# Attention value product with stacked high/low halves in both mixers, and whole-chunk accumulating DMAs for more weight splits

A Trainium2 kernel in Tile, reviewed for correctness before it was run.

## The reference

~~~python
import jax, jax.numpy as jnp
from jax import lax
import numpy as np
D_MODEL = 1024
BATCH = 1
SEQ = 256
DEPTH = 2
A_HEADS = 8
A_HEAD_DIM = 64
A_PATTERNS = ((128, 1), (512, 4), (2048, 16))
A_WIDTH = A_HEADS * A_HEAD_DIM
B_GROUPS = 4
B_GROUP_DIM = 128
B_CHUNK = 128
B_WIDTH = B_GROUPS * B_GROUP_DIM
C_HEADS = 16
C_HEAD_DIM = 64
C_WIDTH = C_HEADS * C_HEAD_DIM
C_BLOCK = 256
C_TOPK = 3
C_QCHUNK = 32
D_FF = 2816
EPS = 1e-6
AB_IN_WIDTH = 3 * A_WIDTH + 2 * B_WIDTH
AB_MIX_WIDTH = A_WIDTH + B_WIDTH
N_EVEN = (DEPTH + 1) // 2
N_ODD = DEPTH // 2
kernel_name = 'hybrid_dilated_gmlp_moba_macaron'
def rms_norm(x, g):
    xf = x.astype(jnp.float32)
    y = xf * lax.rsqrt(jnp.mean(xf * xf, axis=-1, keepdims=True) + EPS)
    return (y * g.astype(jnp.float32)).astype(x.dtype)
def swiglu(x, w_gate, w_up, w_down):
    return (jax.nn.silu(x @ w_gate) * (x @ w_up)) @ w_down
def to_heads(t, n_heads, head_dim):
    b, s, _ = t.shape
    return t.reshape(b, s, n_heads, head_dim).transpose(0, 2, 1, 3)
def from_heads(t):
    b, h, s, hd = t.shape
    return t.transpose(0, 2, 1, 3).reshape(b, s, h * hd)
def dilated_window_attention(q, k, v, window, dilation):
    b, h, s, hd = q.shape
    w = window // dilation
    span = w * dilation
    sp = -(-s // span) * span
    nb = sp // span
    def to_sub(t):
        t = jnp.pad(t, ((0, 0), (0, 0), (0, sp - s), (0, 0)))
        t = t.reshape(b, h, sp // dilation, dilation, hd)
        t = jnp.swapaxes(t, 2, 3)
        return t.reshape(b, h, dilation, nb, w, hd)
    def with_prev(t):
        prev = jnp.pad(t[:, :, :, :-1], ((0, 0), (0, 0), (0, 0), (1, 0), (0, 0), (0, 0)))
        return jnp.concatenate([prev, t], axis=-2)
    qb = to_sub(q)
    kk = with_prev(to_sub(k))
    vv = with_prev(to_sub(v))
    scores = jnp.einsum('bhrnqd,bhrnkd->bhrnqk', qb, kk).astype(jnp.float32) * (hd ** -0.5)
    qi = jnp.arange(w)[:, None]
    kj = jnp.arange(2 * w)[None, :] - w
    dist = qi - kj
    band = (dist >= 0) & (dist <= w)
    has_prev = (jnp.arange(nb)[:, None, None] > 0) | (kj >= 0)[None]
    mask = band[None] & has_prev
    scores = jnp.where(mask, scores, -jnp.inf)
    m = jnp.max(scores, axis=-1, keepdims=True)
    p = jnp.exp(scores - m)
    l = jnp.sum(p, axis=-1, keepdims=True)
    out = jnp.einsum('bhrnqk,bhrnkd->bhrnqd', (p / l).astype(v.dtype), vv)
    lse = (m + jnp.log(l))[..., 0]
    def from_sub(t):
        rest = t.shape[5:]
        t = t.reshape((b, h, dilation, sp // dilation) + rest)
        t = jnp.swapaxes(t, 2, 3).reshape((b, h, sp) + rest)
        return t[:, :, :s]
    return from_sub(out), from_sub(lse)
def mixture_of_dilations(q, k, v):
    outs, lses = [], []
    for window, dilation in A_PATTERNS:
        o, lse = dilated_window_attention(q, k, v, window, dilation)
        outs.append(o.astype(jnp.float32))
        lses.append(lse)
    wts = jax.nn.softmax(jnp.stack(lses, axis=0), axis=0)
    return jnp.sum(wts[..., None] * jnp.stack(outs, axis=0), axis=0).astype(q.dtype)
def chunked_spatial_gating(u, v, v_norm_g, w_s, b_s):
    b, s, g, c = u.shape
    u = jax.nn.gelu(u)
    v = rms_norm(jax.nn.gelu(v), v_norm_g)
    sp = -(-s // B_CHUNK) * B_CHUNK
    v = jnp.pad(v, ((0, 0), (0, sp - s), (0, 0), (0, 0))).reshape(b, sp // B_CHUNK, B_CHUNK, g, c)
    causal = jnp.tril(jnp.ones((B_CHUNK, B_CHUNK), dtype=bool))
    ws = jnp.where(causal[None], w_s, jnp.zeros_like(w_s))
    mixed = jnp.einsum('gpq,bnqgc->bnpgc', ws, v) + jnp.swapaxes(b_s, 0, 1)[None, None, :, :, None]
    mixed = mixed.reshape(b, sp, g, c)[:, :s]
    return (u * mixed).reshape(b, s, g * c)
def ab_mixer(x, w_in, v_norm, w_s, b_s, w_out):
    z = x @ w_in
    qa, ka, va, ub, vb = jnp.split(
        z, [A_WIDTH, 2 * A_WIDTH, 3 * A_WIDTH, 3 * A_WIDTH + B_WIDTH], axis=-1)
    b, s, _ = x.shape
    a_out = mixture_of_dilations(to_heads(qa, A_HEADS, A_HEAD_DIM),
                                 to_heads(ka, A_HEADS, A_HEAD_DIM),
                                 to_heads(va, A_HEADS, A_HEAD_DIM))
    a_out = from_heads(a_out)
    b_out = chunked_spatial_gating(ub.reshape(b, s, B_GROUPS, B_GROUP_DIM),
                                   vb.reshape(b, s, B_GROUPS, B_GROUP_DIM),
                                   v_norm, w_s, b_s)
    return jnp.concatenate([a_out, b_out], axis=-1) @ w_out
def moba_attention(q, k, v):
    b, h, s, hd = q.shape
    sp = -(-s // C_BLOCK) * C_BLOCK
    pad = ((0, 0), (0, 0), (0, sp - s), (0, 0))
    q, k, v = jnp.pad(q, pad), jnp.pad(k, pad), jnp.pad(v, pad)
    nb = sp // C_BLOCK
    topk = min(C_TOPK, nb)
    kb = k.reshape(b, h, nb, C_BLOCK, hd)
    vb = v.reshape(b, h, nb, C_BLOCK, hd)
    k_mean = jnp.mean(kb.astype(jnp.float32), axis=3).astype(k.dtype)
    scale = hd ** -0.5
    n_chunks = sp // C_QCHUNK
    qc = jnp.moveaxis(q.reshape(b, h, n_chunks, C_QCHUNK, hd), 2, 0)
    bi = jnp.arange(b)[:, None, None, None]
    hi = jnp.arange(h)[None, :, None, None]
    block_ids = jnp.arange(nb)
    def one_chunk(args):
        c, qq = args
        start = c * C_QCHUNK
        own = start // C_BLOCK
        qpos = start + jnp.arange(C_QCHUNK)
        gate = jnp.einsum('bhqd,bhnd->bhqn', qq, k_mean).astype(jnp.float32)
        gate = jnp.where(block_ids < own, gate, -jnp.inf)
        _, idx = lax.top_k(gate, topk)
        valid = idx < own
        k_sel = kb[bi, hi, idx]
        v_sel = vb[bi, hi, idx]
        s_sel = jnp.einsum('bhqd,bhqtkd->bhqtk', qq, k_sel).astype(jnp.float32) * scale
        s_sel = jnp.where(valid[..., None], s_sel, -jnp.inf).reshape(b, h, C_QCHUNK, topk * C_BLOCK)
        k_own = lax.dynamic_index_in_dim(kb, own, axis=2, keepdims=False)
        v_own = lax.dynamic_index_in_dim(vb, own, axis=2, keepdims=False)
        s_own = jnp.einsum('bhqd,bhkd->bhqk', qq, k_own).astype(jnp.float32) * scale
        kpos = own * C_BLOCK + jnp.arange(C_BLOCK)
        s_own = jnp.where(kpos[None, :] <= qpos[:, None], s_own, -jnp.inf)
        p = jax.nn.softmax(jnp.concatenate([s_sel, s_own], axis=-1), axis=-1).astype(v.dtype)
        p_sel = p[..., :topk * C_BLOCK].reshape(b, h, C_QCHUNK, topk, C_BLOCK)
        p_own = p[..., topk * C_BLOCK:]
        return (jnp.einsum('bhqtk,bhqtkd->bhqd', p_sel, v_sel)
                + jnp.einsum('bhqk,bhkd->bhqd', p_own, v_own))
    out = lax.map(one_chunk, (jnp.arange(n_chunks), qc))
    out = jnp.moveaxis(out, 0, 2).reshape(b, h, sp, hd)
    return out[:, :, :s]
def c_mixer(x, w_in, w_out):
    q, k, v = jnp.split(x @ w_in, 3, axis=-1)
    o = moba_attention(to_heads(q, C_HEADS, C_HEAD_DIM),
                       to_heads(k, C_HEADS, C_HEAD_DIM),
                       to_heads(v, C_HEADS, C_HEAD_DIM))
    return from_heads(o) @ w_out
def setup_inputs(seed: int = 0) -> dict:
    key = jax.random.key(seed)
    ks = jax.random.split(key, 18)
    f32 = jnp.float32
    def nrm(k, shape, scale):
        return jax.random.normal(k, shape, f32) * scale
    def gain(k, shape):
        return 1.0 + 0.02 * jax.random.normal(k, shape, f32)
    return {
        'x': nrm(ks[0], (BATCH, SEQ, D_MODEL), 1.0),
        'ffn1_norm': gain(ks[1], (DEPTH, D_MODEL)),
        'ffn1_w_gate': nrm(ks[2], (DEPTH, D_MODEL, D_FF), D_MODEL ** -0.5),
        'ffn1_w_up': nrm(ks[3], (DEPTH, D_MODEL, D_FF), D_MODEL ** -0.5),
        'ffn1_w_down': nrm(ks[4], (DEPTH, D_FF, D_MODEL), D_FF ** -0.5),
        'mix_norm': gain(ks[5], (DEPTH, D_MODEL)),
        'ffn2_norm': gain(ks[6], (DEPTH, D_MODEL)),
        'ffn2_w_gate': nrm(ks[7], (DEPTH, D_MODEL, D_FF), D_MODEL ** -0.5),
        'ffn2_w_up': nrm(ks[8], (DEPTH, D_MODEL, D_FF), D_MODEL ** -0.5),
        'ffn2_w_down': nrm(ks[9], (DEPTH, D_FF, D_MODEL), D_FF ** -0.5),
        'ab_w_in': nrm(ks[10], (N_EVEN, D_MODEL, AB_IN_WIDTH), D_MODEL ** -0.5),
        'ab_v_norm': gain(ks[11], (N_EVEN, B_GROUPS, B_GROUP_DIM)),
        'ab_w_spatial': nrm(ks[12], (N_EVEN, B_GROUPS, B_CHUNK, B_CHUNK), B_CHUNK ** -0.5),
        'ab_b_spatial': gain(ks[13], (N_EVEN, B_GROUPS, B_CHUNK)),
        'ab_w_out': nrm(ks[14], (N_EVEN, AB_MIX_WIDTH, D_MODEL), AB_MIX_WIDTH ** -0.5),
        'c_w_in': nrm(ks[15], (N_ODD, D_MODEL, 3 * C_WIDTH), D_MODEL ** -0.5),
        'c_w_out': nrm(ks[16], (N_ODD, C_WIDTH, D_MODEL), C_WIDTH ** -0.5),
        'final_norm': gain(ks[17], (D_MODEL,)),
    }
def reference(x, ffn1_norm, ffn1_w_gate, ffn1_w_up, ffn1_w_down, mix_norm,
              ffn2_norm, ffn2_w_gate, ffn2_w_up, ffn2_w_down,
              ab_w_in, ab_v_norm, ab_w_spatial, ab_b_spatial, ab_w_out,
              c_w_in, c_w_out, final_norm):
    h = x
    for layer in range(DEPTH):
        h = h + 0.5 * swiglu(rms_norm(h, ffn1_norm[layer]),
                             ffn1_w_gate[layer], ffn1_w_up[layer], ffn1_w_down[layer])
        hn = rms_norm(h, mix_norm[layer])
        if layer % 2 == 0:
            i = layer // 2
            h = h + ab_mixer(hn, ab_w_in[i], ab_v_norm[i], ab_w_spatial[i],
                             ab_b_spatial[i], ab_w_out[i])
        else:
            i = layer // 2
            h = h + c_mixer(hn, c_w_in[i], c_w_out[i])
        h = h + 0.5 * swiglu(rms_norm(h, ffn2_norm[layer]),
                             ffn2_w_gate[layer], ffn2_w_up[layer], ffn2_w_down[layer])
    return rms_norm(h, final_norm)
_drawn_inputs = setup_inputs
def setup_inputs(seed=0):
    import zlib
    import numpy as np
    out = dict(_drawn_inputs(seed))
    spreads = {}
    factors = {'ffn1_norm': 4.632,
     'mix_norm': 3.743,
     'ffn2_norm': 5.67,
     'ab_v_norm': 8.0,
     'ab_b_spatial': 6.852,
     'final_norm': 2.871}
    for name, (base, spread) in spreads.items():
        noise = np.random.default_rng([zlib.crc32(name.encode()), seed]).standard_normal(out[name].shape)
        drawn = base * np.exp(spread * noise) if base else spread * noise
        out[name] = __import__('jax').numpy.asarray(drawn.astype(out[name].dtype))
    for name, factor in factors.items():
        out[name] = (out[name] * factor).astype(out[name].dtype)
    return out
~~~

## The kernel before

This version passed the check below.

Parts that the change does not touch are left out, as marked.

~~~python
import math
from contextlib import ExitStack
import numpy as np
import concourse.bass as bass
import concourse.tile as tile
from concourse import mybir
from concourse._compat import with_exitstack
F32 = mybir.dt.float32
F32R = mybir.dt.float32r
AF = mybir.ActivationFunctionType
ALU = mybir.AluOpType
S = 256
D = 1024
NT = S // 128
KD = D // 128
FF = 2816
FT = FF // 128
EPS = 1e-6
HD = 64
SCALE = HD ** -0.5
CH = 2048
XW = 16 + 2 * S
XFIRST = 16 + S
ROWS = np.arange(D).reshape(KD, 4, 32).transpose(1, 0, 2).ravel()
PATTERNS = ((128, 1), (512, 4), (2048, 16))
RAW, SPL = 3, 4
HEAT = 8
LINE, SHIFT = 64, 16
EDGE, GAP = 56, 240
RESET, RESHIFT = 3, 52
DOWN = ((0, 8), (8, 8), (16, 6))
MIX1, MIX2 = (4, 5, 6, 7, 0, 1, 2, 3), (0, 1, 2, 3, 4, 5, 6, 7)
def weight_chunks():
    chunks = []
    def add(m, r, n, c0, c1, shift=0, cuts=(), reset=0, summed=False):
        chunks.append((m[:-1], m[-1], r, n, c0, c1, shift, cuts, reset, summed))
    def cols(m, c0, w, cuts=(), reset=0):
        n = CH // w
        for k in range(0, KD, n):
            add(m, k * 128, n, c0, c0 + w, SHIFT if w == 256 else 0, cuts, reset)
    def ffn(name, layer, last=False, again=(2, 3)):
        first = len(chunks)
        for c in range(0, FF, 256):
            if len(chunks) == 0:
                for k in (0, 4):
                    add((f"{name}_w_gate", f"{name}_w_up", layer), k * 128, 4, c, c + 256, SHIFT,
                        (1, 2, 3) if k else (0.5, 1, 2, 3))
                continue
            for m in ("gate", "up"):
                n = len(chunks)
                cuts = (6,) if first == 0 and n in again else ()
                cols((f"{name}_w_{m}", layer), c, 256, cuts, RESET if n - first in again else 0)
        wd = (f"{name}_w_down", layer)
        if last:
            for k in range(0, FT, 2):
                add(wd, k * 128, 2, 0, D)
            return
        for c in range(0, D, 256):
            for k, n in DOWN:
                add(wd, k * 128, n, c, c + 256, SHIFT)
    def mix(m, order, summed=False):
        for k in order[:4:2]:
            add(m, k * 128, 2, 0, D, SHIFT)
        for c in (0, 512):
            add(m, order[4] * 128, 4, c, c + 512, SHIFT, summed=summed and c == 0)
    ffn("ffn1", 0, again=(2,))
    wab = ("ab_w_in", 0)
    cols(wab, 0, 256)
    cols(wab, 512, 256, reset=RESET)
    cols(wab, 1024, 512)
    cols(wab, 2048, 512)
    for c, n in ((1536, RESET), (1792, 0), (256, RESET), (768, RESET)):
        cols(wab, c, 256, reset=n)
    mix(("ab_w_out", 0), MIX1)
    ffn("ffn2", 0, again=(2,))
    ffn("ffn1", 1, again=())
    wc = ("c_w_in", 0)
    for c in range(4):
        cols(wc, c * 256, 256, reset=RESET if c % 2 else 0)
        cols(wc, 1024 + c * 256, 256, reset=0 if c else RESET)
        if c % 2 == 0:
            cols(wc, 2048 + c * 256, 512)
    mix(("c_w_out", 0), MIX2, True)
    ffn("ffn2", 1, True, again=(2,))
    return chunks
def loads_of(j):
    return 4 if j < 2 else 2 if j < 4 else 1
class Halves:
    def __init__(self, *parts):
# ... lines 90 to 92 left out
class Stream:
    def __init__(self, nc, pools, weights):
        self.nc, (self.raw_pool, self.hi_pool, self.lo_pool) = nc, pools
        self.weights = weights
        self.specs, self.raws, self.parts = [], {}, {}
        self.loaded = self.split = self.done = self.next = 0
        self.held = False
        self.begun = None
    def add(self, nk, w, shift, cuts, reset, summed):
        cuts = (*(cuts or (() if reset else (nk / 2,))), nk)
        self.specs.append((nk, w, loads_of(len(self.specs)), shift, cuts, reset, summed))
    def load_one(self, between=lambda i: None):
        j = self.loaded
        nk, w, loads, *_ = self.specs[j]
        raw = self.raw_pool.tile([128, CH], F32, name="raw")
        n = nk * w // loads
# ... lines 109 to 125 left out
    def split_parts(self):
        j = self.split
        nc = self.nc
        nk, w, _, shift, cuts, reset, summed = self.specs[j]
        raw = self.raws.pop(j)
        his, los = (p.tile([128, CH + LINE], F32R, name=m) for p, m in ((self.hi_pool, "whi"), (self.lo_pool, "wlo")))
        h = w // 2
        far = nk * w - reset * h + RESHIFT // LINE * LINE + RESHIFT
        def at(k):
            return int(k * w) - reset * h + shift
        def part(t, k):
            if k >= reset:
                return t[:, at(k) : at(k) + w]
            return Halves(*(t[:, a : a + h] for a in (far + k * h, shift + k * h)))
        self.parts[j] = tuple([part(t, k) for k in range(nk)] for t in (his, los))
        def split(a, r):
            n = r.free_size()
            hi, lo = his[:, a : a + n], los[:, a : a + n]
            if len(r.shape) == 3:
                hi, lo = (t.rearrange("p (k c) -> p k c", k=reset) for t in (hi, lo))
            nc.scalar.activation(hi, r, AF.Copy)
            if summed:
                nc.scalar.activation(lo, r, AF.Copy, scale=-1.0)
                src = self.weights[j, : 128 * nk * w].rearrange("(p c) -> p c", p=128)
                c0 = a - shift
                nc.gpsimd.dma_start(lo, src[:, c0 : c0 + n], accum_op=ALU.add)
            else:
                nc.vector.tensor_sub(lo, r, hi.bitcast(F32))
        if reset:
            r = raw[:, : reset * w].rearrange("p (k c) -> p k c", k=reset)
            split(far, r[:, :, :h])
            split(shift, r[:, :, h:])
        k0 = reset
        for k1 in cuts:
            split(at(k0), raw[:, int(k0 * w) : int(k1 * w)])
            k0 = k1
            yield
        self.split += 1
    def pump(self):
        n = len(self.specs)
        while True:
            if self.loaded < n and self.loaded - RAW < self.split:
                self.load_one()
            elif not self.held and self.split < self.loaded and self.split - SPL < self.done:
                self.split_one()
            else:
                break
    def hold(self):
        self.held = True
    def release(self, tc, behind, one=False):
        with ExitStack() as s:
            for b in behind:
# ... lines 178 to 194 left out
def trunk(ctx: ExitStack, tc: tile.TileContext, a, out):
    nc = tc.nc
    cp = ctx.enter_context(tc.tile_pool(name="cp", bufs=1))
    wk = ctx.enter_context(tc.tile_pool(name="wk", bufs=2))
    xp = ctx.enter_context(tc.tile_pool(name="xp", bufs=1))
    raw_pool = ctx.enter_context(tc.tile_pool(name="rawp", bufs=RAW, side="right"))
    ctx.enter_context(tc.tile_pool(name="edge", bufs=1, side="right")).tile([128, EDGE], F32, name="edge")
    hi_pool = ctx.enter_context(tc.tile_pool(name="hip", bufs=SPL, side="right"))
    lo_pool = ctx.enter_context(tc.tile_pool(name="lop", bufs=SPL, side="right"))
    ps = ctx.enter_context(tc.tile_pool(name="ps", bufs=8, space=bass.MemoryType.PSUM))
    dram = ctx.enter_context(tc.tile_pool(name="dram", bufs=1, space=bass.MemoryType.DRAM))
    def bank():
        return ps.tile([128, 512], F32, name="bank")
    st = Stream(nc, (raw_pool, hi_pool, lo_pool), a["weights"])
    for ms, _, _, n, c0, c1, *how in weight_chunks():
        st.add(n, len(ms) * (c1 - c0), *how)
    def rows(v, n):
        return bass.AP(tensor=v.tensor, offset=v.offset, ap=[[0, 128], [1, n]])
    gT = cp.tile([128, 5 * KD], F32, name="gT")
    half_neg = cp.tile([128, 8], F32, name="half_neg")
    ident = cp.tile([128, 128], F32, name="ident")
    ones = cp.tile([128, 128], F32, name="ones")
    nc.gpsimd.memset(ones, 1.0)
    nc.gpsimd.affine_select(ident, ones, pattern=[[1, 128]], compare_op=ALU.is_equal, fill=0.0,
                            base=0, channel_multiplier=-1)
    nc.gpsimd.memset(half_neg, -0.5)
    all_ones = cp.tile([128, 128], F32R, name="all_ones")
    X = cp.tile([128, KD // 2, XW], F32, name="x")
    def x2(i):
        return X[:, i, 16:].rearrange("p (k s) -> p k s", k=2)
    def x1(k):
        return X[:, k // 2, 16 + k % 2 * S : 16 + k % 2 * S + S]
    def mm3(p, sh, sl, mh, ml, start, stop):
        nc.tensor.matmul(p, sh, mh, start=start, stop=False)
        nc.tensor.matmul(p, sh, ml, start=False, stop=False)
        nc.tensor.matmul(p, sl, mh, start=False, stop=stop)
    def split(hi, lo, src):
        return nc.scalar.activation(hi, src, AF.Copy), nc.vector.tensor_sub(lo, src, hi.bitcast(F32))
    def rsqrt(y, m, n):
        nc.gpsimd.tensor_tensor(y, m, half_neg[:, :n], op=ALU.pow)
    xp.tile([128, GAP], F32, name="gap")
    xT, norm = {}, {}
    def both(t):
        return t.rearrange("p (j s) -> p j s", j=2)
    def twice(v):
        return v.unsqueeze(1).to_broadcast([128, 2, S])
    class Next:
        def __init__(self, phase):
            n, layer = ((0, 0), (1, 0), (2, 0), (0, 1), (1, 1), (2, 1))[phase]
            self.col = (n * 2 + layer - 1) * KD
            xT["h"] = xp.tile([128, KD, S], F32R, name="xTh")
            xT["l"] = xp.tile([128, KD, S], F32R, name="xTl")
            self.sq = []
        def gain(self, k):
            if self.col < 0:
                return X[:, k // 2, k % 2 : k % 2 + 1]
            return gT[:, self.col + k : self.col + k + 1]
        def hi(self, k, src):
            nc.scalar.activation(xT["h"][:, k], src, AF.Copy, scale=self.gain(k))
        def lo(self, k, src):
            return nc.vector.scalar_tensor_tensor(xT["l"][:, k], src, self.gain(k), xT["h"][:, k].bitcast(F32),
                                                  op0=ALU.mult, op1=ALU.subtract)
        def pair(self, i, p, row=None, pool=None, squares=None):
# ... lines 258 to 260 left out
            else:
                t = pool.tile([128, 2, S], F32, name="part")
# ... lines 263 to 271 left out
        def squares(self, i):
            q = wk.tile([128, 2, S], F32, name="sq" if i else "acc", bufs=1)
# ... lines 274 to 285 left out
        def sums(self):
# ... lines 287 to 290 left out
            m = wk.tile([128, NT], F32, name="ms")
            nc.vector.tensor_scalar(m, p[:, :NT], EPS, None, op0=ALU.add)
            self.root(m)
        def root(self, m):
            y = wk.tile([128, NT], F32, name="rstd")
            rsqrt(y, m, NT)
            norm["col"] = y
        def everywhere(self, h, l, m, r, y):
# ... lines 299 to 308 left out
            norm["row"] = wk.tile([128, S], F32, name="row", bufs=1)
            nc.vector.scalar_tensor_tensor(norm["row"], r, 1.5, y, op0=ALU.add, op1=ALU.mult)
            norm["half"] = wk.tile([128, S], F32, name="half", bufs=1)
            nc.scalar.activation(norm["half"], norm["row"], AF.Copy, scale=0.5)
        def spread(self):
            y = norm["col"]
            b = wk.tile([128, NT, 128], F32, name="wide", bufs=1)
            for t in range(NT):
                nc.scalar.activation(b[:, t], ones, AF.Copy, scale=y[:, t : t + 1])
            p = bank()
            nc.tensor.transpose(p[:, :128], b[:, 0], ident)
            nc.tensor.matmul(p[:, 128:S], b[:, 1], ident, start=True, stop=True)
            norm["row"] = wk.tile([128, S], F32, name="row", bufs=1)
            nc.scalar.activation(norm["row"], p[:, :S], AF.Copy)
            norm["half"] = wk.tile([128, S], F32, name="half", bufs=1)
            nc.scalar.activation(norm["half"], p[:, :S], AF.Copy, scale=0.5)
    nxt = None
    def rowwise(p, t, kk, w, k):
        ts = slice(t * 128, (t + 1) * 128)
        h, l = xT["h"][:, kk, ts], xT["l"][:, kk, ts]
        mm3(p, h, l, w[0][k], w[1][k], kk == 0, kk == KD - 1)
    def colwise(p, w, groups=((0, range(KD)), (1, range(KD)))):
        n = 0
        for j, ks in groups:
            cs = slice(j * 128, (j + 1) * 128)
            for k in ks:
                mm3(p[:, j * S : (j + 1) * S], w[0][k][:, cs], w[1][k][:, cs], xT["h"][:, k], xT["l"][:, k],
                    n == 0, n == 2 * KD - 1)
                n += 1
    TURNS = tuple((j, ks) for ks in (range(4), range(4, 6), range(6, 8)) for j in range(2))
    LATE = ((0, range(6)), (1, range(6)), (0, range(6, 8)), (1, range(6, 8)))
    def project(mix, order, phase, after):
        nonlocal nxt
        mh, ml = (m.rearrange("p k t c -> p k (t c)") for m in mix)
        banks = [bank() for _ in range(4)]
        def part(d, w, i, c, k, first, last):
            mm3(banks[d // 2][:, d % 2 * S : (d % 2 + 1) * S], w[0][i][:, c : c + 128], w[1][i][:, c : c + 128],
                mh[:, k], ml[:, k], first and d % 2 == 0, last and d % 2 == 1)
        for i, k in enumerate(order[:4]):
            if i % 2 == 0:
                w = st.take()
            for d in range(KD):
                part(d, w, i % 2, d * 128, k, i == 0, False)
            if i % 2 == 1:
                st.free()
# ... lines 354 to 356 left out
        def second(i, ds):
            for d in ds:
                part(d, ws[d // 4], i, d % 4 * 128, order[4 + i], False, i == 3)
        for i in range(3):
            second(i, range(4))
# ... lines 362 to 378 left out
    def begin(fp):
        nonlocal nxt
        def load_x(queue, i, c0=0, c1=XW):
            at = 128 * (i * XW + c0)
            queue.dma_start(X[:, i, c0:c1], a["x"][at : at + 128 * (c1 - c0)].rearrange("(p c) -> p c", p=128))
# ... lines 384 to 387 left out
        warm = fp.tile([128, 128], F32, name="warm")
        nc.vector.memset(warm, 0.0)
        nc.scalar.activation(fp.tile([128, 1], F32, name="first"), warm[:, :1], AF.Copy)
# ... lines 391 to 430 left out
    def ffn(phase):
        nonlocal nxt
        with tc.tile_pool(name="fp", bufs=1) as fp:
            hT = [fp.tile([128, FT, S], F32R, name=n) for n in ("hTh", "hTl")]
            last = phase == 5
            parts = [fp.tile([128, S], F32R, name=n) for n in ("acch", "accl")]
            if last:
                fg = [fp.tile([128, D], F32, name=f"fg{i}") for i in range(3)]
                parts += [fg[1][:, i * S : (i + 1) * S] for i in range(3)]
                nc.scalar.dma_start(fg[0], rows(a["final_norm"], D))
                xr = [fp.tile([128, D], F32, name=f"xr{t}") for t in range(NT)]
                xn = [fp.tile([128, D], F32, name=f"xn{t}") for t in range(NT)]
            else:
                parts += [fp.tile([128, S], F32, name=n) for n in ("mean", "sqrt", "inverse")]
# ... lines 445 to 447 left out
            def turn_features():
                for t in range(NT):
# ... lines 450 to 453 left out
                    away = dram.tile([128, D], F32, name=f"away{t}")
# ... lines 455 to 459 left out
            def gated(k, pg, pu):
                g = fp.tile([128, 2, S], F32, name="gs", bufs=2)
                nc.vector.tensor_mul(g, both(pg), twice(norm["row"]))
                nc.scalar.activation(g, g, AF.Silu)
                hm = fp.tile([128, 2, S], F32, name="hm", bufs=2)
                nc.vector.tensor_mul(hm, g, both(pu))
                split(hT[0][:, k : k + 2], hT[1][:, k : k + 2], hm)
            late = {0: 4, 3: 2}.get(phase, 3)
            for n in range(FT):
                k, m = n - n % 2, n % 2
                if phase == n == 0:
                    with tc.manual_schedule():
                        ready += begin(fp)
                elif phase or n > 1:
                    p = bank()
                    w = st.take()
                    colwise(p, w, *(() if n else (TURNS,)))
                    st.free()
                    ready.append(p)
                if last and n == 1:
                    nxt.sums()
                if phase == 2 and n == 1:
                    nc.tensor.matmul(bank()[:, :1], ones, ones[:, :1], start=True, stop=True)
                if n == late - 1:
                    nxt.everywhere(*parts)
                if last and n == 6:
                    turn_back()
                if n == late:
                    for i in range(0, n, 2):
                        gated(i, *ready[i : i + 2])
                elif n > late and m == 1:
                    gated(k, *ready[-2:])
            if last:
                half = wk.tile([128, NT], F32, name="halfcol", bufs=1)
                nc.vector.tensor_scalar(half, norm["col"], 0.5, None, op0=ALU.mult)
                finish(hT, half, xr, xn, fg)
                return
            row = norm["half"]
            nxt = Next(phase + 1)
            for c in range(4):
                b = bank()
                for k0, n in DOWN:
                    w = st.take()
                    for kk in range(n):
                        k = k0 + kk
                        for j in range(2):
                            cs = slice(j * 128, (j + 1) * 128)
                            mm3(b[:, j * S : (j + 1) * S], w[0][kk][:, cs], w[1][kk][:, cs], hT[0][:, k], hT[1][:, k],
                                k == j == 0, k == FT - 1 and j == 1)
# ... lines 509 to 511 left out
    def finish(hT, half, xr, xn, fg):
# ... lines 513 to 533 left out
        ss = [wk.tile([128, 2], F32, name="ss") for _ in range(NT)]
        def add(t, sl, b):
            xs = xr[t][:, sl]
            nc.vector.scalar_tensor_tensor(xs, b, half[:, t : t + 1], xs, op0=ALU.mult, op1=ALU.add)
        def gained(t, sl):
            nc.vector.tensor_mul(fg[1 + t][:, sl], xr[t][:, sl], fg[0][:, sl])
        def square(t, sl, i):
            nc.scalar.activation(xn[t][:, sl], xr[t][:, sl], AF.Square, scale=1.0 / math.sqrt(D),
                                 accum_out=ss[t][:, i : i + 1])
        def total(t):
            m = wk.tile([128, 1], F32, name="mf")
            nc.vector.tensor_scalar(m, ss[t][:, 0:1], ss[t][:, 1:2], EPS, op0=ALU.add, op1=ALU.add)
            return m
        def final(t, m, cut):
            y = wk.tile([128, 1], F32, name="rf")
# ... lines 549 to 565 left out
        for q, (c0, c1) in enumerate(((0, 512), (512, 768), (768, D))):
            b = rest[:, :256] if q == 2 else banks[1, q]
            for i, k in enumerate(tail):
                w = [u[i % 2][:, c0:c1] for u in ws[i // 2]]
                mm3(b[:, : c1 - c0], *(v[:, k, 128:] for v in hT), *w, q == 2 and i == 0, k == FT - 1)
            sl = slice(c0, c1)
            if q == 0:
                add(1, sl, b)
                square(1, sl, 0)
                gained(1, sl)
            elif q == 1:
                add(1, slice(512, D), b)
                square(1, sl, 1)
                gained(1, sl)
                part_sum = total(1)
            else:
                add(1, sl, b[:, :256])
                m = wk.tile([128, 1], F32, name="mf")
                xs = xr[1][:, sl]
                nc.vector.tensor_tensor_reduce(xn[1][:, sl], xs, xs, 1.0 / D, part_sum, op0=ALU.mult, op1=ALU.add,
                                               accum_out=m)
                gained(1, sl)
                final(1, m, 384)
    def make_attention(mp, mask_cols, nheads, v, mix, rows=False):
        qs, ks, probs, pts, put_ks = {}, {}, {}, {}, {}
        pairs, flying = (4, 5) if rows else (2, 4)
        keys = [[mp.tile([128, 2, S], F32R, name=f"k{i}{j}") for j in range(2)] for i in range(pairs)]
        seconds = [] if rows else [mp.tile([128, 2 * S + LINE], F32R, name=f"ql{i}") for i in range(2)]
        for j in range(2):
            o = slice(64 - j * 64, 128 - j * 64)
            for pair in keys:
                nc.gpsimd.memset(pair[j][o, 1].bitcast(F32), 0.0)
            for t in seconds:
                nc.gpsimd.memset(t[o, SHIFT + j * S : SHIFT + (j + 1) * S].bitcast(F32), 0.0)
        mask = mp.tile([128, 384], F32, name="mask")
        nc.scalar.dma_start(mask, a["consts"][:, mask_cols])
        def scaled(bk):
            t = mp.tile([128, S], F32, name="qk", bufs=3)
            nc.vector.tensor_mul(t, bk[:, :S], norm["row"])
            return t
        def early(p):
            return rows or p < 2
        def sides(j):
            return slice(j * 64, j * 64 + 64), slice(64 - j * 64, 128 - j * 64)
        def put_q(p, bk):
            t = bk[:, :S] if rows else scaled(bk)
            qq = mp.tile([128, 2 * S + LINE], F32R, name="q", bufs=pairs)
            both_cs = [slice(SHIFT + j * S, SHIFT + (j + 1) * S) for j in range(2)]
            for j, cs in enumerate(both_cs):
                r, _ = sides(j)
                nc.scalar.activation(qq[r, cs], t[r, :], AF.Copy)
            for j, cs in enumerate(both_cs):
                q = qq[:, cs]
                r, o = sides(j)
                if early(p):
                    nc.vector.tensor_sub(q[o, :], t[r, :], q[r, :].bitcast(F32))
                    qs[2 * p + j] = q, None
                else:
                    ql = seconds[p - 2][:, cs]
                    nc.vector.tensor_sub(ql[r, :], t[r, :], q[r, :].bitcast(F32))
                    nc.gpsimd.tensor_copy(q[o, :], q[r, :].bitcast(F32))
                    qs[2 * p + j] = q, ql
        def put_k(p, bk):
# ... lines 629 to 640 left out
            if p == 1 or p == 3 and not rows:
                nc.scalar.activation(wk.tile([128, 2], F32, name="l")[:, :1], t[:, :1], AF.Exp, scale=0.0)
        def scores(h):
# ... lines 644 to 648 left out
            pr = mp.tile([128, 384], F32, name="pr", bufs=flying)
            nm = wk.tile([128, 2], F32, name="nm")
            l = wk.tile([128, 2], F32, name="l")
            if ql is None:
# ... lines 653 to 655 left out
                added = mp.tile([128, 128], F32, name="added", bufs=2)
# ... lines 657 to 663 left out
            else:
                added = mask[:, :128]
                for b in range(2):
                    bs = slice(b * 128, b * 128 + 128)
                    nc.tensor.matmul(sc[:, b * S : (b + 1) * S], q[:, bs], k[:, 0], start=True, stop=False)
                    nc.tensor.matmul(sc[:, b * S : (b + 1) * S], ql[:, bs], k[:, 0], start=False, stop=True)
            for b, (c0, n) in enumerate(((0, 128), (128, 256))):
                cs = slice(c0, c0 + n)
                nc.vector.tensor_tensor_reduce(pr[:, cs], sc[:, b * S : b * S + n], mask[:, cs] if b else added,
                                               norm["score"][:, b : b + 1] if rows else -SCALE, 3e38,
                                               op0=ALU.add, op1=ALU.min, accum_out=nm[:, b : b + 1])
                power = nc.scalar.activation(pr[:, cs], pr[:, cs], AF.Exp, bias=nm[:, b : b + 1], scale=-1.0,
                                             accum_out=l[:, b : b + 1])
            rl = wk.tile([128, 2], F32, name="rl")
            nc.vector.reciprocal(rl, l)
            for b, (c0, n) in enumerate(((0, 128), (128, 256))):
                cs = slice(c0, c0 + n)
                engine = nc.gpsimd if h < nheads - (4 if rows else 2) else nc.vector
                share = engine.tensor_scalar(pr[:, cs], pr[:, cs], rl[:, b : b + 1], None, op0=ALU.mult)
            probs[h] = pr
            return power, share
        def turn(h):
            p, j = divmod(h, 2)
            pr = probs.pop(h)
            tp = bank()
            for i in range(3):
                nc.tensor.transpose(tp[:, i * 128 : (i + 1) * 128], pr[:, i * 128 : (i + 1) * 128], ident)
            if j == 0:
                pts[p] = [mp.tile([128, 2, 384], F32R, name=n, bufs=2) for n in ("pth", "ptl")]
            return split(pts[p][0][:, j, :], pts[p][1][:, j, :], tp[:, :384])
        def weighted(p):
            o = bank().rearrange("p (j c) -> p j c", j=2)
            pth, ptl = pts.pop(p)
            vs = slice(p * 128, (p + 1) * 128)
            mm3(o, v[0][:, 0, vs], v[1][:, 0, vs], pth[:, :, :256], ptl[:, :, :256], True, False)
            mm3(o[:, :, 128:], v[0][:, 1, vs], v[1][:, 1, vs], pth[:, :, 256:], ptl[:, :, 256:], False, True)
            ms = [[m[j * 64 : j * 64 + 64, p] for m in mix] for j in range(2)]
            os = [o[j * 64 : j * 64 + 64, j, :].rearrange("p (t c) -> p t c", t=NT) for j in range(2)]
            for (hi, _), src in zip(ms, os):
                first = nc.scalar.activation(hi, src, AF.Copy)
            for (hi, lo), src in zip(ms, os):
                second = nc.vector.tensor_sub(lo, src, hi.bitcast(F32))
            return first, second
        return put_q, put_k, scores, turn, weighted, put_ks
    def mix_tiles(mp):
        return [mp.tile([128, KD, NT, 128], F32R, name=n) for n in ("mixh", "mixl")]
    def v_tiles(mp, n):
        return [mp.tile([128, NT, n], F32R, name=m) for m in ("vth", "vtl")]
    class Slots:
        def __init__(self):
            self.events, self.now = {}, 0
        def at(self, slots, f):
            for i, s in enumerate(slots):
                self.events.setdefault(s, []).append((f, i))
        def step(self, *_):
            for f, i in self.events.pop(self.now, []):
                f(i)
            self.now += 1
    def tile_of(p, w, j, ks=range(KD)):
        cs = slice(j * 128, (j + 1) * 128)
        for k in ks:
            mm3(p[:, :S], w[0][k][:, cs], w[1][k][:, cs], xT["h"][:, k], xT["l"][:, k], k == 0, k == KD - 1)
    def tiles(put, c, step):
        w = st.take()
        for j in range(2):
            p = bank()
            tile_of(p, w, j)
            put(2 * c + j, p)
            step()
        st.free()
    def first_tiles(put_q, put_k, step):
        ps4 = [bank() for _ in range(4)]
        w = st.take()
        for j, ks in LATE:
# ... lines 738 to 744 left out
        tile_of(ps4[2], w, 0)
        step()
        tile_of(ps4[3], w, 1, range(4, KD))
        step()
        nxt.spread()
        norm["score"] = wk.tile([128, NT], F32, name="score", bufs=1)
        nc.vector.tensor_scalar(norm["score"], norm["col"], -SCALE, None, op0=ALU.mult)
        for j in range(2):
            put_q(j, ps4[j])
            put_k(j, ps4[2 + j])
        st.free()
    def token_block(evict, step):
        pb = [bank(), bank()]
        for i in range(2):
            w = st.take()
            for t in range(NT):
                for k in range(4):
                    rowwise(pb[t], t, i * 4 + k, w, k)
                step()
            st.free()
        for t in range(NT):
            evict(t, pb[t])
    def put_v(v, t, p, c0=0):
        cs = slice(c0, c0 + 512)
        y = norm["col"][:, t : t + 1]
        nc.scalar.activation(v[0][:, t, cs], p, AF.Copy, scale=y)
        nc.vector.scalar_tensor_tensor(v[1][:, t, cs], p, y, v[0][:, t, cs].bitcast(F32),
                                       op0=ALU.mult, op1=ALU.subtract)
    def ab_mixer(phase):
        with tc.tile_pool(name="mp", bufs=1) as mp:
            mix = mix_tiles(mp)
            v = v_tiles(mp, 512)
            vn = mp.tile([128, NT, 512], F32, name="vn")
            uT = mp.tile([128, 4, S], F32, name="uT")
            put_q, put_k, scores, turn, weighted, _ = make_attention(mp, slice(0, 384), 8, v, mix)
            vgain = mp.tile([128, 512], F32, name="vgain")
            nc.scalar.dma_start(vgain, rows(a["ab_v_norm"][0], 512))
            wsT = mp.tile([128, 4, 128], F32, name="wsT")
            nc.scalar.dma_start(wsT, a["spatial"])
            nc.gpsimd.affine_select(wsT, wsT, pattern=[[0, 4], [1, 128]], compare_op=ALU.is_ge, fill=0.0,
                                    base=0, channel_multiplier=-1)
            sbias = mp.tile([128, 512], F32, name="sbias")
            nc.scalar.dma_start(sbias, rows(a["ab_b_spatial"][0], 512))
            def keep_g(t, p):
                g = mp.tile([128, 512], F32, name="gv")
                nc.scalar.activation(g, p, AF.Gelu_apprx_tanh, scale=norm["col"][:, t : t + 1])
                ss = wk.tile([128, 4], F32, name="ssg")
                for q in range(4):
                    nc.scalar.activation(vn[:, t, q * 128 : (q + 1) * 128], g[:, q * 128 : (q + 1) * 128], AF.Square,
                                         accum_out=ss[:, q : q + 1])
                m = wk.tile([128, 4], F32, name="msg")
                nc.vector.tensor_scalar(m, ss, 1.0 / 128, EPS, op0=ALU.mult, op1=ALU.add)
                y = wk.tile([128, 4], F32, name="rsg")
# ... lines 798 to 802 left out
            def mixing(g):
# ... lines 804 to 807 left out
                tmp = mp.tile([128, NT, 128], F32, name="tmp", bufs=2)
                pv = p[:, :S].rearrange("p (t c) -> p t c", t=NT)
                for t in range(NT):
                    nc.vector.tensor_add(tmp[:, t, :], pv[:, t, :], sbias[:, g * 128 : (g + 1) * 128])
                nc.vector.tensor_mul(tmp, tmp, uT[:, g, :].rearrange("p (t c) -> p t c", t=NT))
                hi, lo = (m[:, 4 + g] for m in mix)
                nc.scalar.activation(hi, tmp, AF.Copy)
                nc.gpsimd.tensor_sub(lo, tmp, hi.bitcast(F32))
            slots = Slots()
            slots.at((15, 16, 16, 17), mixing)
            slots.at((17,), lambda _: st.hold())
            slots.at((6, 7, 8, 9, 20), scores)
            slots.at((20,), lambda _: st.release(tc, scores(5), True))
            slots.at((21,), lambda _: scores(6))
            slots.at((21,), lambda _: scores(7))
            slots.at((10, 10, 12, 12, 22), turn)
            slots.at((22,), lambda _: st.release(tc, turn(5), True))
            slots.at((23,), lambda _: turn(6))
            slots.at((23,), lambda _: st.split_first(tc, turn(7)))
            slots.at((13, 14, 24), weighted)
            slots.at((25,), lambda _: st.release(tc, weighted(3)))
            def put_u(i, p):
                nc.vector.tensor_mul(uT[:, i, :], p[:, :S], norm["row"])
                nc.scalar.activation(uT[:, i, :], uT[:, i, :], AF.Gelu_apprx_tanh)
            step = slots.step
            first_tiles(put_q, put_k, step)
            token_block(lambda t, p: put_v(v, t, p), step)
            token_block(keep_g, step)
            for put, c in ((put_u, 0), (put_u, 1), (put_q, 1), (put_k, 1)):
                tiles(put, c, step)
            project(mix, MIX1, phase, step)
            assert not slots.events
    def c_mixer(phase):
        with tc.tile_pool(name="mp", bufs=1) as mp:
            mix = mix_tiles(mp)
            v = v_tiles(mp, D)
            put_q, put_k, scores, turn, weighted, put_ks = make_attention(mp, slice(384, 768), 16, v, mix, True)
            slots = Slots()
            slots.at((5, 6, 7, 8, 12, 13, 14, 16, 17, 18, 19, 20, 24, 24, 25), scores)
            slots.at((25,), lambda _: scores(15))
            slots.at((9, 9, 11, 11, 16, 16, 19, 19, 21, 21, 23), turn)
            slots.at((23,), lambda _: turn(11))
            slots.at((21,), lambda _: st.hold())
            slots.at((26, 26, 27), lambda i: turn(12 + i))
            slots.at((27,), lambda _: st.split_first(tc, turn(15)))
            slots.at((11, 13, 18, 21), weighted)
            slots.at((23,), lambda _: st.release(tc, [*weighted(4), *put_ks[7]], True))
            slots.at((25,), lambda _: weighted(5))
            slots.at((28,), lambda _: st.release(tc, weighted(6), True))
            slots.at((29,), lambda _: st.release(tc, weighted(7), True))
            step = slots.step
            for c in range(4):
                if c:
                    tiles(put_q, c, step)
                    tiles(put_k, c, step)
                else:
                    first_tiles(put_q, put_k, step)
                if c % 2 == 0:
                    token_block(lambda t, p: put_v(v, t, p, c * 256), step)
            project(mix, MIX2, phase, step)
            assert not slots.events
    ffn(0)
    ab_mixer(1)
    ffn(2)
    ffn(3)
    c_mixer(4)
    ffn(5)
def _constants():
# ... lines 876 to 879 left out
    for window, dilation in PATTERNS:
        count += (dist >= 0) & (dist % dilation == 0) & (dist <= window)
    with np.errstate(divide="ignore"):
        ma = np.where(count > 0, np.log(np.maximum(count, 1)) / SCALE, -1e30)
    mc = np.where(dist >= 0, 0.0, -1e30)
# ... lines 885 to 914 left out
def kernel(**inputs):
# ... lines 916 to 919 left out
    for name, v in _layout({n: np.asarray(v) for n, v in inputs.items()}).items():
        v = np.ascontiguousarray(v)
        arrays[f"in_{name}"] = v
        args[name] = nc.dram_tensor(f"in_{name}", v.shape, mybir.dt.from_np(v.dtype), kind="ExternalInput").ap()
    out = nc.dram_tensor("out", (1, S, D), F32, kind="ExternalOutput").ap()
# ... lines 925 to 931 left out
~~~

## The change

The change moves work off VectorE and TensorE in the two mixers. More weight chunks get their low part from a negated copy plus an accumulating DMA, issued once per chunk instead of once per piece. For the first head pairs, V is stored with each head's high and low halves side by side, so one stationary load covers both and three 256-column matmuls per head replace the wider set; the halves are then added across partitions. The warm-up matmul of phase 2 is pinned behind the preceding projection, and buffer counts and the hold point in the second mixer are adjusted to fit.

~~~diff
--- before.py
+++ after.py
@@ -33,12 +33,12 @@
 def weight_chunks():
     chunks = []
     def add(m, r, n, c0, c1, shift=0, cuts=(), reset=0, summed=False):
         chunks.append((m[:-1], m[-1], r, n, c0, c1, shift, cuts, reset, summed))
-    def cols(m, c0, w, cuts=(), reset=0):
+    def cols(m, c0, w, cuts=(), reset=0, summed=False):
         n = CH // w
         for k in range(0, KD, n):
-            add(m, k * 128, n, c0, c0 + w, SHIFT if w == 256 else 0, cuts, reset)
+            add(m, k * 128, n, c0, c0 + w, SHIFT if w == 256 else 0, cuts, reset, summed)
     def ffn(name, layer, last=False, again=(2, 3)):
         first = len(chunks)
         for c in range(0, FF, 256):
             if len(chunks) == 0:
@@ -57,31 +57,31 @@
             return
         for c in range(0, D, 256):
             for k, n in DOWN:
                 add(wd, k * 128, n, c, c + 256, SHIFT)
-    def mix(m, order, summed=False):
-        for k in order[:4:2]:
-            add(m, k * 128, 2, 0, D, SHIFT)
-        for c in (0, 512):
-            add(m, order[4] * 128, 4, c, c + 512, SHIFT, summed=summed and c == 0)
+    def mix(m, order, summed):
+        for i in range(2):
+            add(m, order[2 * i] * 128, 2, 0, D, SHIFT, summed=i in summed)
+        for i in range(2):
+            add(m, order[4] * 128, 4, i * 512, (i + 1) * 512, SHIFT, summed=2 + i in summed)
     ffn("ffn1", 0, again=(2,))
     wab = ("ab_w_in", 0)
     cols(wab, 0, 256)
     cols(wab, 512, 256, reset=RESET)
     cols(wab, 1024, 512)
     cols(wab, 2048, 512)
     for c, n in ((1536, RESET), (1792, 0), (256, RESET), (768, RESET)):
         cols(wab, c, 256, reset=n)
-    mix(("ab_w_out", 0), MIX1)
+    mix(("ab_w_out", 0), MIX1, (0, 1))
     ffn("ffn2", 0, again=(2,))
     ffn("ffn1", 1, again=())
     wc = ("c_w_in", 0)
     for c in range(4):
         cols(wc, c * 256, 256, reset=RESET if c % 2 else 0)
-        cols(wc, 1024 + c * 256, 256, reset=0 if c else RESET)
+        cols(wc, 1024 + c * 256, 256, reset=0 if c else RESET, summed=c == 3)
         if c % 2 == 0:
             cols(wc, 2048 + c * 256, 512)
-    mix(("c_w_out", 0), MIX2, True)
+    mix(("c_w_out", 0), MIX2, (0, 2, 3))
     ffn("ffn2", 1, True, again=(2,))
     return chunks
 def loads_of(j):
     return 4 if j < 2 else 2 if j < 4 else 1
@@ -145,11 +145,11 @@
                 hi, lo = (t.rearrange("p (k c) -> p k c", k=reset) for t in (hi, lo))
             nc.scalar.activation(hi, r, AF.Copy)
             if summed:
                 nc.scalar.activation(lo, r, AF.Copy, scale=-1.0)
-                src = self.weights[j, : 128 * nk * w].rearrange("(p c) -> p c", p=128)
-                c0 = a - shift
-                nc.gpsimd.dma_start(lo, src[:, c0 : c0 + n], accum_op=ALU.add)
+                if a + n == at(nk):
+                    src = self.weights[j, : 128 * nk * w].rearrange("(p c) -> p c", p=128)
+                    nc.gpsimd.dma_start(los[:, at(0) : at(nk)], src, accum_op=ALU.add)
             else:
                 nc.vector.tensor_sub(lo, r, hi.bitcast(F32))
         if reset:
             r = raw[:, : reset * w].rearrange("p (k c) -> p k c", k=reset)
@@ -226,9 +226,9 @@
         return X[:, k // 2, 16 + k % 2 * S : 16 + k % 2 * S + S]
     def mm3(p, sh, sl, mh, ml, start, stop):
         nc.tensor.matmul(p, sh, mh, start=start, stop=False)
         nc.tensor.matmul(p, sh, ml, start=False, stop=False)
-        nc.tensor.matmul(p, sl, mh, start=False, stop=stop)
+        return nc.tensor.matmul(p, sl, mh, start=False, stop=stop)
     def split(hi, lo, src):
         return nc.scalar.activation(hi, src, AF.Copy), nc.vector.tensor_sub(lo, src, hi.bitcast(F32))
     def rsqrt(y, m, n):
         nc.gpsimd.tensor_tensor(y, m, half_neg[:, :n], op=ALU.pow)
@@ -331,11 +331,12 @@
         n = 0
         for j, ks in groups:
             cs = slice(j * 128, (j + 1) * 128)
             for k in ks:
-                mm3(p[:, j * S : (j + 1) * S], w[0][k][:, cs], w[1][k][:, cs], xT["h"][:, k], xT["l"][:, k],
-                    n == 0, n == 2 * KD - 1)
+                done = mm3(p[:, j * S : (j + 1) * S], w[0][k][:, cs], w[1][k][:, cs], xT["h"][:, k], xT["l"][:, k],
+                           n == 0, n == 2 * KD - 1)
                 n += 1
+        return done
     TURNS = tuple((j, ks) for ks in (range(4), range(4, 6), range(6, 8)) for j in range(2))
     LATE = ((0, range(6)), (1, range(6)), (0, range(6, 8)), (1, range(6, 8)))
     def project(mix, order, phase, after):
         nonlocal nxt
@@ -472,15 +473,16 @@
                         ready += begin(fp)
                 elif phase or n > 1:
                     p = bank()
                     w = st.take()
-                    colwise(p, w, *(() if n else (TURNS,)))
+                    done = colwise(p, w, *(() if n else (TURNS,)))
                     st.free()
                     ready.append(p)
                 if last and n == 1:
                     nxt.sums()
                 if phase == 2 and n == 1:
-                    nc.tensor.matmul(bank()[:, :1], ones, ones[:, :1], start=True, stop=True)
+                    with tc.issue_after(done.ins):
+                        nc.tensor.matmul(bank()[:, :1], ones, ones[:, :1], start=True, stop=True)
                 if n == late - 1:
                     nxt.everywhere(*parts)
                 if last and n == 6:
                     turn_back()
@@ -587,9 +589,9 @@
                 gained(1, sl)
                 final(1, m, 384)
     def make_attention(mp, mask_cols, nheads, v, mix, rows=False):
         qs, ks, probs, pts, put_ks = {}, {}, {}, {}, {}
-        pairs, flying = (4, 5) if rows else (2, 4)
+        pairs, flying, apart = (4, 5, 4) if rows else (2, 4, 2)
         keys = [[mp.tile([128, 2, S], F32R, name=f"k{i}{j}") for j in range(2)] for i in range(pairs)]
         seconds = [] if rows else [mp.tile([128, 2 * S + LINE], F32R, name=f"ql{i}") for i in range(2)]
         for j in range(2):
             o = slice(64 - j * 64, 128 - j * 64)
@@ -599,9 +601,9 @@
                 nc.gpsimd.memset(t[o, SHIFT + j * S : SHIFT + (j + 1) * S].bitcast(F32), 0.0)
         mask = mp.tile([128, 384], F32, name="mask")
         nc.scalar.dma_start(mask, a["consts"][:, mask_cols])
         def scaled(bk):
-            t = mp.tile([128, S], F32, name="qk", bufs=3)
+            t = mp.tile([128, S], F32, name="qk", bufs=2 if rows else 3)
             nc.vector.tensor_mul(t, bk[:, :S], norm["row"])
             return t
         def early(p):
             return rows or p < 2
@@ -688,16 +690,31 @@
             tp = bank()
             for i in range(3):
                 nc.tensor.transpose(tp[:, i * 128 : (i + 1) * 128], pr[:, i * 128 : (i + 1) * 128], ident)
             if j == 0:
-                pts[p] = [mp.tile([128, 2, 384], F32R, name=n, bufs=2) for n in ("pth", "ptl")]
-            return split(pts[p][0][:, j, :], pts[p][1][:, j, :], tp[:, :384])
+                pts[p] = mp.tile([128, 2, 2, 384], F32R, name="pt", bufs=2)
+            return split(pts[p][:, j, 0], pts[p][:, j, 1], tp[:, :384])
         def weighted(p):
+            pt = pts.pop(p)
+            if p < apart:
+                s = mp.tile([128, 384 if rows else 512], F32, name="gv")
+                for j in range(2):
+                    o = bank()
+                    stays = [v[:, t, p, 2 * j * HD : 2 * (j + 1) * HD] for t in range(NT)]
+                    nc.tensor.matmul(o[:, :S], stays[0], pt[:, j, 0, :S], start=True, stop=False)
+                    nc.tensor.matmul(o[:, 128:384].rearrange("p (a c) -> p a c", a=2), stays[1], pt[:, j, :, S:],
+                                     start=False, stop=False, skip_group_check=True)
+                    nc.tensor.matmul(o[:, :S], stays[0], pt[:, j, 1, :S], start=False, stop=True)
+                    r, other = sides(j)
+                    nc.scalar.activation(s[r, :384], o[other, :384], AF.Copy)
+                    nc.vector.tensor_add(s[r, :384], o[r, :384], s[r, :384])
+                nc.vector.tensor_add(s[:, 128:S], s[:, 128:S], s[:, S:384])
+                hi, lo = (m[:, p].rearrange("p t c -> p (t c)") for m in mix)
+                return split(hi, lo, s[:, :S])
             o = bank().rearrange("p (j c) -> p j c", j=2)
-            pth, ptl = pts.pop(p)
-            vs = slice(p * 128, (p + 1) * 128)
-            mm3(o, v[0][:, 0, vs], v[1][:, 0, vs], pth[:, :, :256], ptl[:, :, :256], True, False)
-            mm3(o[:, :, 128:], v[0][:, 1, vs], v[1][:, 1, vs], pth[:, :, 256:], ptl[:, :, 256:], False, True)
+            vh, vl = ([v[:, t, p, 2 * i * HD : 2 * (i + 1) * HD] for t in range(NT)] for i in range(2))
+            mm3(o, vh[0], vl[0], pt[:, :, 0, :S], pt[:, :, 1, :S], True, False)
+            mm3(o[:, :, 128:], vh[1], vl[1], pt[:, :, 0, S:], pt[:, :, 1, S:], False, True)
             ms = [[m[j * 64 : j * 64 + 64, p] for m in mix] for j in range(2)]
             os = [o[j * 64 : j * 64 + 64, j, :].rearrange("p (t c) -> p t c", t=NT) for j in range(2)]
             for (hi, _), src in zip(ms, os):
                 first = nc.scalar.activation(hi, src, AF.Copy)
@@ -707,9 +724,9 @@
         return put_q, put_k, scores, turn, weighted, put_ks
     def mix_tiles(mp):
         return [mp.tile([128, KD, NT, 128], F32R, name=n) for n in ("mixh", "mixl")]
     def v_tiles(mp, n):
-        return [mp.tile([128, NT, n], F32R, name=m) for m in ("vth", "vtl")]
+        return mp.tile([128, NT, n // (2 * HD), 4 * HD], F32R, name="vt")
     class Slots:
         def __init__(self):
             self.events, self.now = {}, 0
         def at(self, slots, f):
@@ -763,14 +780,19 @@
                 step()
             st.free()
         for t in range(NT):
             evict(t, pb[t])
-    def put_v(v, t, p, c0=0):
-        cs = slice(c0, c0 + 512)
+    def put_v(v, apart, t, p, c0=0):
         y = norm["col"][:, t : t + 1]
-        nc.scalar.activation(v[0][:, t, cs], p, AF.Copy, scale=y)
-        nc.vector.scalar_tensor_tensor(v[1][:, t, cs], p, y, v[0][:, t, cs].bitcast(F32),
-                                       op0=ALU.mult, op1=ALU.subtract)
+        p0 = c0 // (2 * HD)
+        cut = min(max(apart, p0), p0 + 4)
+        for a, b, how in ((p0, cut, "q (j i c)"), (cut, p0 + 4, "q (i j c)")):
+            if a < b:
+                to = v[:, t, a:b].rearrange(f"p {how} -> p i q j c", i=2, j=2)
+                src = p[:, (a - p0) * 128 : (b - p0) * 128].rearrange("p (q j c) -> p q j c", j=2, c=HD)
+                nc.scalar.activation(to[:, 0], src, AF.Copy, scale=y)
+                nc.vector.scalar_tensor_tensor(to[:, 1], src, y, to[:, 0].bitcast(F32),
+                                               op0=ALU.mult, op1=ALU.subtract)
     def ab_mixer(phase):
         with tc.tile_pool(name="mp", bufs=1) as mp:
             mix = mix_tiles(mp)
             v = v_tiles(mp, 512)
@@ -830,9 +852,9 @@
                 nc.vector.tensor_mul(uT[:, i, :], p[:, :S], norm["row"])
                 nc.scalar.activation(uT[:, i, :], uT[:, i, :], AF.Gelu_apprx_tanh)
             step = slots.step
             first_tiles(put_q, put_k, step)
-            token_block(lambda t, p: put_v(v, t, p), step)
+            token_block(lambda t, p: put_v(v, 2, t, p), step)
             token_block(keep_g, step)
             for put, c in ((put_u, 0), (put_u, 1), (put_q, 1), (put_k, 1)):
                 tiles(put, c, step)
             project(mix, MIX1, phase, step)
@@ -846,9 +868,9 @@
             slots.at((5, 6, 7, 8, 12, 13, 14, 16, 17, 18, 19, 20, 24, 24, 25), scores)
             slots.at((25,), lambda _: scores(15))
             slots.at((9, 9, 11, 11, 16, 16, 19, 19, 21, 21, 23), turn)
             slots.at((23,), lambda _: turn(11))
-            slots.at((21,), lambda _: st.hold())
+            slots.at((22,), lambda _: st.hold())
             slots.at((26, 26, 27), lambda i: turn(12 + i))
             slots.at((27,), lambda _: st.split_first(tc, turn(15)))
             slots.at((11, 13, 18, 21), weighted)
             slots.at((23,), lambda _: st.release(tc, [*weighted(4), *put_ks[7]], True))
@@ -862,9 +884,9 @@
                     tiles(put_k, c, step)
                 else:
                     first_tiles(put_q, put_k, step)
                 if c % 2 == 0:
-                    token_block(lambda t, p: put_v(v, t, p, c * 256), step)
+                    token_block(lambda t, p: put_v(v, 4, t, p, c * 256), step)
             project(mix, MIX2, phase, step)
             assert not slots.events
     ffn(0)
     ab_mixer(1)
~~~

## The check

The check is the build for the chip, then a run in the instruction-level simulator with its race detector on. The run must end, and the outputs must be finite and agree with the reference within bounds. The ways it can end:

A. it passes
B. a data race: two accesses to the same memory (SBUF, PSUM or DRAM) that nothing orders, a PSUM bank conflict among them
C. a semaphore race: a wait that different increments can meet, or an increment or clear that is not ordered with a wait and can change what the wait sees
D. deadlock or hang: instructions wait on each other for ever, whether the build finds the cycle, the simulator stops, or the run times out
E. NaN or inf turns up in an output or on the way
F. wrong values: finite, but they differ from the reference by more than the check allows
G. a read of memory that was never written or still holds another tile's data, or an access out of bounds
H. the build refuses the kernel: no space, an operand or instruction that the hardware rules do not allow, or a check of the builder such as low-precision accumulation
I. the chip stops the program with an error

## The review, before the run

**PSUM group in `weighted`, the riskiest place.** For `p < apart`, each head takes its own bank.
- The first matmul writes `o[:, :S]` with `start=True`, which clears the written-bits of the whole bank in all four quadrants (the Trainium skill, "PSUM — Partial Sum Buffer").
- The second writes columns 128:384 with `start=False`. Columns 128:256 are set and add; columns 256:384 are clear and overwrite. That mix is presumably why it carries `skip_group_check=True`.
- The third adds the low probabilities to 0:256 and stops. `project` already opens a bank on one half and stops on the other, so stopping on a subset is accepted.
- Columns 384:512 are never read.

**Arithmetic.** `pt[:, j, 0, :S]` holds keys 0 for both query blocks, and `pt[:, j, :, S:]` holds keys 1 for query block 1, high then low. Rows 0–63 hold V-high products and rows 64–127 V-low products. `s[r]` receives `o[other]` and then adds `o[r]`. For j=0 that fills partitions 0–63 and for j=1 partitions 64–127, matching the old mix rows. Columns 256:384 are then added to 128:256. The total is (Vh+Vl)(Ph+Pl). All 128×384 of `s` is written before it is read.

**Ordering.** The VectorE add reads the `s[r]` that ScalarE wrote from the same bank, so the two readers are serialised. It has one PSUM and one SBUF input.

**V layout.** In the first mixer, `cut` = 2 gives groups (0,2) and (2,4). In the second, c0=0 gives (0,4) and c0=512 gives p0=4, cut=4, so only (4,8). The slices `2 * j * HD` and `2 * i * HD` match `(j i c)` and `(i j c)`. The operands of `scalar_tensor_tensor` now have three free dims. In `(j i c)` the steps are 256 and 128 with j=2, so they merge to two; in `(i j c)`, j and c merge. A narrow dimension limit in the builder is the only worry here.

**Summed chunks.** `a + n == at(nk)` holds only for the last cut, after both ScalarE pieces have written `lo`. The DMA covers `at(0):at(nk)`, which is nk·w = 2048 columns in every summed case. No summed chunk has a reset: c==3 gives reset 0. A row of 2048 elements equals the 2048 element count that the skill's DMA page gives for the accumulate unit, so it sits on the limit. Tile sees the DMA as an access to both pieces and to the later matmul reads.

**Slots.**
- `pt`, two buffers: in the second mixer `weighted(0..3)` run at slots 11, 13, 18, 21 and pairs 2–5 begin at 16, 19, 21, 23. Each reuse follows its last reader.
- `gv`, one buffer: `keep_g` finishes after slot 11 and `weighted(0)` and `weighted(1)` follow at 13 and 14. No interleaving.
- `qk` with two buffers: assuming the part of `put_k` left out reads its copy there and then, reuse is safe.
- Banks: the two `o` tiles are consumed one after the other, beside at most two projection banks.

**Hold at 22.** Freeing the third query chunk after slot 21 now splits the third output chunk before the hold. The release at 23 would then reach the fourth, whose slot belongs to the last key chunk. All that chunk's matmuls are already traced when step 23 runs, so no cycle arises. `release` is not shown; a strict assertion inside it would matter.

**Space.** The second mixer gains 1536 bytes for `gv` and loses 1024 for `qk`. My count is about 212,400 of about 212,800 usable bytes per partition, tight but inside. Keeping three `qk` buffers would not have fitted, which explains the cut.

**Warm-up matmul.** `done` is always bound in phase 2, and the edge points to an earlier TensorE instruction.

Least trust: the mixed overwrite/accumulate matmul in `weighted`, then SBUF space and the operand-dimension rules at build.

A 80%, B 2%, C 1%, D 3%, E 1%, F 4%, G 2%, H 6%, I 1%

Forecast: A

## The result

The version passed the check. It also gave the right result on a Trainium2 chip.

## Why

The run passed and the chip agreed with the reference. No earlier try and no run with a part left out is shown, so the points below rest on the code. Every "slip" below is not run.

**PSUM group in `weighted`.**
- Each head has its own `o = bank()`. The first matmul (`o[:, :S]`, `start=True`) clears the bank's written-bits and sets those of columns 0:256.
- The second writes 128:384 with `start=False`. It adds on 128:256, where the bits are set, and overwrites 256:384, where they are clear. The third adds to 0:256. TensorE completes matmuls in program order.
- The stationary has 128 columns, so every quadrant is fully covered.
- Slip: `start=True` on the second matmul would clear the bits of 0:256. The first product would be lost in 128:256, and the third matmul would overwrite 0:128.

**Sum across halves.**
- `nc.scalar.activation(s[r, :384], o[other, :384], AF.Copy)` brings one half to the head's own rows. The following `tensor_add` reads `s[r, :384]`, so it waits for that copy, and the two reads of one bank do not overlap.
- `s[:, 128:S] + s[:, S:384]` adds the second key block's low-probability product to query block 1. Both heads fill `s`, 64 partitions each, before that line reads it.
- Slip: leaving out that last add would drop the second key block's low-probability product from query block 1.

**V layout.** Reader and writer take the split point from different places: `apart` in `make_attention` is 4 or 2, and the calls pass `put_v(v, 4, …)` and `put_v(v, 2, …)`. They agree. For `c0` = 512, `p0` is 4 and `cut` is 4, so only the `(i j c)` order is used, which is what pairs 4 to 7 read. Unequal numbers would give finite wrong values, because both orders have the same size.

**Accumulating DMA.**
- The DMA now covers `los[:, at(0) : at(nk)]` and is issued only when `a + n == at(nk)`. With reset 0 the default cuts are `nk/2` and `nk`, so both negated copies are in code before it. It overlaps both, so Tile orders it after them.
- Slip: without the guard, the first piece would issue an accumulate over a half not yet written, and the first half would receive the weights twice.
- A summed chunk with a reset would also break, since `at(0)` moves back by `reset * h`. No summed chunk has one: in `cols(wc, 1024 + c * 256, …)`, c = 3 gives `reset=0`.

**Shared slots.** In the second mixer `pt` has two buffers. Pairs 2 to 5 first write at slots 16, 19, 21 and 23. The pairs whose slots they take were last read by `weighted` at 11, 13, 18 and 21. In the first mixer `gv` also serves `keep_g`, whose two uses are traced before `weighted(0)`.

**Pinned matmul.** `done` comes from `colwise` in the same trip, so the edge points backwards in code.

**Not settled.** Most of `release` and all of `split_first` are left out, so the effect of `st.hold()` at 22 cannot be traced in the printed code; what is known is that the check and the chip run passed with it. The build accepted the space and operand shapes, but no byte total is shown. Whether a row longer than 2048 elements would still accumulate correctly is open.

## On a chip

A simulator pass does not by itself show that the chip's PSUM written-bits treat the mixed add-and-overwrite matmul as modelled, nor that accumulating DMAs land as ordered under real timing. The Trainium skill's page "PSUM — Partial Sum Buffer" says that the chip raises no error when one group clears another's bits, so only comparing values shows it. Here the result on a Trainium2 chip was right; other timings are not run.

## The review in hindsight

The forecast was right. The deciding step was the column-by-column account of the PSUM group: "Columns 128:256 are set and add; columns 256:384 are clear and overwrite." It was followed by the check that `other` and `r` pick the two halves for each head. The DMA step was sound as well, with the guard, the two cuts and `reset` each closed by a line.

Two small flaws remain. "Freeing the third query chunk after slot 21" concerns c = 3, which is the fourth query chunk, while the same paragraph counts output chunks from one. "Keeping three `qk` buffers would not have fitted" is stated as fact but rests on a hand count of bytes with a few hundred to spare; no build of this version with three is shown. The V paragraph also did not note that `put_v` and `make_attention` take the split point from separate literals, though the numbers it used do agree.

## What to carry to other kernels

When matmuls of one PSUM group cover different columns, write down for each column range whether its bits are set or clear at each matmul. Check also that, until the group is finished, no later matmul with `start=True` writes the same bank and quadrants. When an accumulating DMA is widened from pieces to a whole buffer, check that it is issued once, after every piece it covers is written, and that the buffer is contiguous over that range. When a layout depends on a split point, compare the number the writer uses with the number the reader uses.
